# A change to a kernel

A Trainium2 kernel in raw Bass. Each change is traced through the code before it is run; then its result is given, and at the end why.

## The inputs

From the reference program:

~~~python
D_MODEL = 1024
BATCH = 1
SEQ = 1024
DEPTH = 2
GRID_W = 64
CTX_LEN = 256
HEAD_DIM = 64
Q_BLOCK = 128
WINDOW = 128
ROPE_THETA = 10000.0
RMS_EPS = 1e-6
GN_EPS = 64e-5
N_EVEN = (DEPTH + 1) // 2
N_ODD = DEPTH // 2
A_HEADS = D_MODEL // (2 * HEAD_DIM)
A_KV_HEADS = A_HEADS // 4
B_HEADS = D_MODEL // (2 * HEAD_DIM)
B_LORA = 64
A_WIDTH = A_HEADS * HEAD_DIM
A_KV_WIDTH = A_KV_HEADS * HEAD_DIM
B_WIDTH = B_HEADS * HEAD_DIM
B_PROJ = 3 * B_WIDTH + 4 * B_LORA
EVEN_IN = A_WIDTH + 2 * A_KV_WIDTH + B_PROJ + A_WIDTH + B_WIDTH
EVEN_MIX = A_WIDTH + B_WIDTH
C_HEADS = D_MODEL // HEAD_DIM
C_KV_HEADS = C_HEADS // 4
C_WIDTH = C_HEADS * HEAD_DIM
C_KV_WIDTH = C_KV_HEADS * HEAD_DIM
ODD_IN = C_WIDTH + 2 * C_KV_WIDTH + C_WIDTH
kernel_name = 'hybrid_dit_gqa_rwkv7_swa_prefix'
_drawn_inputs = setup_inputs
def setup_inputs(seed: int = 0) -> dict:
    key = jax.random.key(seed)
    ks = jax.random.split(key, 27)
    f32 = jnp.float32
    D = D_MODEL
    def nrm(k, shape, s):
        return jax.random.normal(k, shape, f32) * s
    return {
        'x': nrm(ks[0], (BATCH, SEQ, D), 1.0),
        'c': nrm(ks[1], (BATCH, D), 1.0),
        'ctx': nrm(ks[2], (BATCH, CTX_LEN, D), 1.0),
        'c_ctx': nrm(ks[3], (D,), 1.0),
        'w_mod': nrm(ks[4], (DEPTH, D, 3 * D), 0.5 * D ** -0.5),
        'b_mod': nrm(ks[5], (DEPTH, 3 * D), 0.01),
        'g_pre': 1.0 + nrm(ks[6], (DEPTH, D), 0.05),
        'g_post': 1.0 + nrm(ks[7], (DEPTH, D), 0.05),
        'w_in_even': nrm(ks[8], (N_EVEN, D, EVEN_IN), D ** -0.5),
        'w_out_even': nrm(ks[9], (N_EVEN, EVEN_MIX, D), EVEN_MIX ** -0.5),
        'qn_a': 1.0 + nrm(ks[10], (N_EVEN, HEAD_DIM), 0.05),
        'kn_a': 1.0 + nrm(ks[11], (N_EVEN, HEAD_DIM), 0.05),
        'mu_b': jax.random.uniform(ks[12], (N_EVEN, B_PROJ), f32, 0.1, 0.9),
        'w0_b': nrm(ks[13], (N_EVEN, 2, B_WIDTH), 0.5),
        'w2_b': nrm(ks[14], (N_EVEN, 2, B_LORA, B_WIDTH), B_LORA ** -0.5),
        'a0_b': nrm(ks[15], (N_EVEN, 2, B_WIDTH), 0.5),
        'a2_b': nrm(ks[16], (N_EVEN, 2, B_LORA, B_WIDTH), B_LORA ** -0.5),
        'kk_b': 0.85 + nrm(ks[17], (N_EVEN, B_WIDTH), 0.05),
        'ka_b': 1.0 + nrm(ks[18], (N_EVEN, B_WIDTH), 0.05),
        'rk_b': nrm(ks[19], (N_EVEN, B_HEADS, HEAD_DIM), 0.1),
        'gn_w_b': 1.0 + nrm(ks[20], (N_EVEN, B_WIDTH), 0.05),
        'gn_b_b': nrm(ks[21], (N_EVEN, B_WIDTH), 0.01),
        'w_in_odd': nrm(ks[22], (N_ODD, D, ODD_IN), D ** -0.5),
        'w_out_odd': nrm(ks[23], (N_ODD, C_WIDTH, D), C_WIDTH ** -0.5),
        'qn_c': 1.0 + nrm(ks[24], (N_ODD, HEAD_DIM), 0.05),
        'kn_c': 1.0 + nrm(ks[25], (N_ODD, HEAD_DIM), 0.05),
        'sink_c': nrm(ks[26], (N_ODD, C_HEADS), 0.5),
    }
def setup_inputs(seed=0):
    import zlib
    import numpy as np
    out = dict(_drawn_inputs(seed))
    spreads = {}
    factors = {'g_post': 2.842,
     'qn_a': 8.0,
     'kn_a': 8.0,
     'kk_b': 6.764,
     'ka_b': 2.721,
     'gn_w_b': 4.337,
     'gn_b_b': 8.0,
     'qn_c': 8.0,
     'kn_c': 8.0,
     'sink_c': 8.0}
    for name, (base, spread) in spreads.items():
        noise = np.random.default_rng([zlib.crc32(name.encode()), seed]).standard_normal(out[name].shape)
        drawn = base * np.exp(spread * noise) if base else spread * noise
        out[name] = __import__('jax').numpy.asarray(drawn.astype(out[name].dtype))
    for name, factor in factors.items():
        out[name] = (out[name] * factor).astype(out[name].dtype)
    return out
~~~

## The kernel

This version passes the check below. Parts that the changes do not touch are left out, as marked.

~~~python
from contextlib import ExitStack
import numpy as np
import concourse.bass as bass
from concourse import mybir
F32 = mybir.dt.float32
F32R = mybir.dt.float32r
ALU = mybir.AluOpType
ACT = mybir.ActivationFunctionType
AX = mybir.AxisListType.X
AXS = mybir.AxisListType.XY
P = 128
D = 1024
SEQ = 1024
CTX = 256
TOK = SEQ + CTX
NT = TOK // P
NTX = SEQ // P
NTC = CTX // P
KC = D // P
# ... lines 20 to 26 left out
BW = 512
PAIRS = BW // P
# ... lines 29 to 31 left out
NFC = BPROJ // P
# ... lines 33 to 35 left out
DECAY = float(np.exp(-0.5))
# ... lines 37 to 50 left out
def constant_tables():
# ... lines 52 to 72 left out
    parts.append(rot)
# ... lines 74 to 78 left out
    for turn, fixed in ((np.cos, 1.0), (np.sin, 0.0)):
        parts.append(np.concatenate([turn(ang).T[pair], np.full((P, CTX), fixed)], axis=1))
# ... lines 81 to 83 left out
class Stage:
    def __init__(self, nc, name):
        self.nc, self.name, self.stack, self.signals = nc, name, ExitStack(), []
    def sb(self, name, shape, dt=F32):
        return self.stack.enter_context(self.nc.sbuf_tensor(f"{self.name}_{name}", shape, dt))
    def ps(self, name, shape):
        return self.stack.enter_context(self.nc.psum_tensor(f"{self.name}_{name}", shape, F32))
    def sem(self, name):
        self.signals.append(self.nc.alloc_semaphore(f"{self.name}_{name}"))
# ... lines 93 to 101 left out
def loop(eng, n, body, peel=True):
# ... lines 103 to 107 left out
    elif n > start:
        with eng.Fori(start, n) as i:
            body(i)
def two_slots(eng, n, body):
# ... lines 112 to 114 left out
    if n >= 2:
        loop(eng, n // 2, pair)
# ... lines 117 to 125 left out
def projected(nc, name, l, src_x, src_ctx, g_pre, mod, w, jobs, gains, consts, mu=None, modulate=None, decay=None):
# ... lines 127 to 133 left out
    NU = len(units)
    kind = [jobs[j]["kind"] for j, _ in units]
    ends = {max(u for u in range(NU) if units[u][0] == j): j for j in range(len(jobs))}
    last_of = {j: u for u, j in ends.items()}
    def rank(kinds):
        return [sum(kind[k] in kinds for k in range(u)) for u in range(NU)]
# ... lines 140 to 142 left out
    xs_units = [u for u in range(NU) if kind[u] != "mix"]
    mix_rank = [sum(jobs[k]["kind"] == "mix" for k in range(j)) for j in range(len(jobs))]
    order = [("T", t) for t in range(4)]
    for item in (("U", 0), ("T", 4), ("U", 1), ("T", 5), ("T", 6), ("T", 7), ("U", 2), ("T", 8), ("U", 3), ("T", 9)):
        order.append(item)
    order += [("U", u) for u in range(4, NU + 4)]
    ropes = [u for u in range(NU) if kind[u] == "rope"]
    issued = [0, 0]
    rope_stored = []
    for u in ropes:
        rope_stored.append(issued[rope_rank[u] % 2])
        issued[rope_rank[u] % 2] += jobs[units[u][0]]["stores"] * 16
    index_of = {item: x for x, item in enumerate(order)}
    LATE = [(0, 2 * D), (1, 0), (1, D), (1, 2 * D)] if modulate else []
    LATE_AT, NWL, QW = 6, 3, D // 4
    SG = 256
    NSG, PT = TOK // SG, SG // P
    items = [x for b in range(PAIRS) for x in [("N", b, s) for s in range(NSG)] + [
        ("X", b, s, d) for s in range(NSG) for d in range(2)]] if decay else []
# ... lines 162 to 168 stand in the diff
        if not decay or what != "U":
            return range(0)
        return range(slot_of_unit[i], slot_of_unit[i + 1])
    def item(t):
        return items[t] if 0 <= t < len(items) else ("-",)
    def n_of(b, s, d):
        return (b * NSG + s) * 2 + d
    def q_of(b, s):
        return b * NSG + s
    with Stage(nc, name) as st:
        early = ExitStack()
        def early_sb(n, shape, dt=F32):
            return early.enter_context(nc.sbuf_tensor(f"{name}_{n}", shape, dt)) if decay else st.sb(n, shape, dt)
        if modulate:
            with nc.sbuf_tensor(f"{name}_wm", [P, KC, 2 * D], F32) as wm, nc.sbuf_tensor(f"{name}_bias", [P, 512], F32) as bias:
# ... lines 184 to 189 left out
        ident = st.sb("ident", [P, P])
        block1 = st.sb("block1", [P, P])
# ... lines 192 to 198 left out
        acc = [st.ps(f"acc{a}", [P, 512]) for a in range(NA)]
        aux = st.ps("aux", [P, 4, 512])
        if decay:
# ... lines 202 to 207 stand in the diff
            "low", "w_high", "w_low", "summed", "taken", "sig", "gated", "v_turned", "v_moved")
        (table_in, tabled, measured, h_rooted, h_squared, swapped, halved, refined, cosined, rotated, normed, split_hi,
         split_lo) = st.sems("table_in", "tabled", "measured", "h_rooted", "h_squared", "swapped", "halved", "refined",
# ... lines 211 to 222 left out
        if mu is not None:
# ... lines 224 to 228 left out
            half = st.sb("half", [P, NFC])
# ... lines 230 to 241 left out
        if decay:
# ... lines 243 to 245 left out
        if decay:
# ... lines 247 to 256 left out
        if decay:
            streams, wcs, vtok, bonus, w0, w2, a0, a2, k_k, k_a, r_k = decay
            rkvz = jobs[mix_jobs[0]]["dst"]
            carry = st.sb("carry", [P, 2, SG])
            tz, za = st.sb("tz", [P, TOK]), st.sb("za", [P, TOK])
            w2s, a2s = st.sb("w2s", [P, BW]), st.sb("a2s", [P, BW])
            w0h, a0h = st.sb("w0h", [P, 2, PAIRS]), st.sb("a0h", [P, 2, PAIRS])
# ... lines 264 to 270 stand in the diff
            falls = st.sb("falls", [P, 2, SG // CHUNK, CHUNK + 1])
            b_, bon = (st.sb(n, [P, SG]) for n in ("b_", "bon"))
            km = st.sb("km", [P, 2, 2, SG])
            streams_out = st.sb("streams_out", [P, 2, PT, 4 * P])
            vt_out = st.sb("vt_out", [P, PT, P])
            tot = st.sb("tot", [P, 2, 2, NT])
            (cleared, dc_in, z_in, tanhed, k_in, prepared, squared_k, squares_in, clamped, rooted_k, halved_k, newton, refined_k,
             unit, lora_w, lora_a, rate_t, rate_done, sig_done, summed_r, exp_to, exp_from, b_made, mixed_k,
             km_done, r_done, b_done, kd_done, a_done, bon_sum, bon_done, bon_stored, values_in, values_read, values_stored,
             totals) = st.sems(
                "cleared", "dc_in", "z_in", "tanhed", "k_in", "prepared", "squared_k", "squares_in", "clamped", "rooted_k",
                "halved_k", "newton", "refined_k", "unit", "lora_w", "lora_a", "rate_t", "rate_done", "sig_done", "summed_r",
                "exp_to", "exp_from", "b_made", "mixed_k", "km_done", "r_done", "b_done", "kd_done",
                "a_done", "bon_sum", "bon_done", "bon_stored", "values_in", "values_read", "values_stored", "totals")
            rkv_in, s_stored, tot_stored = (st.sems(f"{n}0", f"{n}1") for n in ("rkv_in", "s_stored", "tot_stored"))
        wv = w.rearrange("(k p) n -> p k n", p=P)
        def is_kind(u, which):
            return 0 <= u < NU and kind[u] == which
        def which_of(t):
            return 0 if t < NTX else 1
        def free_xs(eng, u):
            q = xs_rank[u]
            if q < 2:
                return
            v = xs_units[q - 2]
            if kind[v] == "rope":
                eng.wait_ge(measured, rope_rank[v] + 1)
                eng.wait_ge(cosined, rope_rank[v] + 1)
            elif kind[v] == "gate":
                eng.wait_ge(gated, gate_rank[v] + 1)
            else:
                eng.wait_ge(v_turned, value_rank[v] + 1)
# ... lines 303 to 306 left out
        with nc.Block() as block:
            @block.sync
            def _(sp):
# ... lines 310 to 318 left out
                if modulate:
# ... lines 320 to 324 left out
                    for q in range(4):
                        sp.dma_start(bias[32 * q:32 * q + 32], b_mod[0:1, q * 512:(q + 1) * 512].to_broadcast([32, 512])
# ... lines 327 to 330 left out
                sp.dma_start(ident[:], consts[:, C_ID:C_ID + P]).then_inc(ident_in, 16)
# ... lines 332 to 334 left out
                sp.dma_start(block1[:], consts[:, C_ONES:C_ONES + P]).then_inc(loaded, 16)
# ... lines 336 to 357 left out
                def load_z():
# ... lines 359 to 361 left out
                    sp.dma_start(tz[:], rkvz[12]).then_inc(z_in, 16)
                    sp.dma_start(za[:], rkvz[13]).then_inc(z_in, 16)
                    sp.dma_start(a2s[:], a2.rearrange("d r n -> (d r) n")).then_inc(dc_in, 16)
                    sp.dma_start(w2s[:], w2.rearrange("d r n -> (d r) n")).then_inc(dc_in, 16)
                    with nc.allow_non_contiguous_dma(reason="columns of 512 values"):
                        for dst, src in ((kkc, k_k), (kac, k_a), (rkc, r_k)):
                            sp.dma_start(dst[:], src.rearrange("(c p) -> p c", p=P)).then_inc(dc_in, 16)
                        for d in range(2):
                            sp.dma_start(w0h[:, d], w0[d].rearrange("(c p) -> p c", p=P)).then_inc(dc_in, 16)
                            sp.dma_start(a0h[:, d], a0[d].rearrange("(c p) -> p c", p=P)).then_inc(dc_in, 16)
                def load_keys(b):
                    stored_mix(2 + 3 * b)
                    if b >= 1:
                        sp.wait_ge(unit, b * NSG)
                    sp.dma_start(k_all[:], rkvz[PAIRS + b]).then_inc(k_in, 16)
                def load_rkv(q):
                    b, c0 = q // NSG, q % NSG * SG
# ... lines 379 to 388 left out
                if decay:
# ... lines 390 to 392 left out
                    for b in range(PAIRS):
                        done = unit_of(items.index(("N", b - 1, NSG - 1)) + 2) + 1 if b else 0
                        loads.append((max(CLEAR_AT + 1, ready(2 + 3 * b), done), 2, load_keys, (b,)))
                        for s_ in range(NSG):
                            q = q_of(b, s_)
                            free = unit_of(items.index(("X", (q - 2) // NSG, (q - 2) % NSG, 1)) + 2) + 1 if q >= 2 else 0
                            loads.append((max(CLEAR_AT + 1, ready(4 + 3 * b), free), 3, load_rkv, (q,)))
# ... lines 400 to 402 left out
            def _(act):
# ... lines 404 to 407 left out
                def first(t):
# ... lines 409 to 414 left out
                    act.activation(sq, x[:, s], ACT.Square, accum_out=ss[:, s:s + 1]).then_inc(squared, 1)
                    act.wait_ge(squared, t + 1)
                    act.activation(rt[:, s:s + 1], ss[:, s:s + 1], ACT.Sqrt, scale=1.0 / D, bias=eps[:]).then_inc(rooted, 1)
                def keep_high(t):
                    act.wait_ge(turned, t + 1)
                    act.activation(hi[:, :, t * P:(t + 1) * P], tr[t % 2], ACT.Copy).then_inc(high, 1)
                def read(u):
                    _, n = seg(u)
                    src = acc[u % NA][:, 0:n]
                    if kind[u] == "mix":
# ... lines 425 to 430 left out
                        act.activation(pad[:, m % 2, PADS[q]:PADS[q] + n], src, ACT.Copy).then_inc(taken, 1)
# ... lines 432 to 434 left out
                    to = xs[:, xs_rank[u] % 2, 0:n]
                    if kind[u] == "gate":
                        act.activation(to, src, ACT.Tanh, scale=0.5).then_inc(sig, 1)
                    elif kind[u] == "value":
                        act.activation(to, src, ACT.Copy).then_inc(taken, 1)
                    else:
                        act.activation(to, src, ACT.Copy)
                        act.activation(hsq[:, rope_rank[u] % 2, 0:n], src, ACT.Square).then_inc(taken, 1)
                def go_on(u):
                    _, n = seg(u)
                    if kind[u] == "rope":
# ... lines 446 to 449 left out
                        act.activation(hr[:, 0, 0:n], ms[:, 0:n], ACT.Abs_reciprocal_sqrt, scale=1.0 / HD, bias=eps[:]).then_inc(h_rooted, 1)
                        act.wait_ge(h_rooted, k + 1)
                        act.activation(hz[:, 0, 0:n], hr[:, 0, 0:n], ACT.Square, scale=(0.5 / HD) ** 0.5).then_inc(h_squared, 1)
                    else:
# ... lines 454 to 457 left out
                        act.activation(outs[:, s, 0:n], vt[:, 0:n], ACT.Copy).then_inc(v_moved, 1)
                def head_high(u):
# ... lines 460 to 464 left out
                    act.activation(hs[:, k % 2, 0:n], ho[:, 0:n], ACT.Copy).then_inc(split_hi, 1)
# ... lines 466 to 483 left out
                        act.wait_ge(l_summed, m - NWL + 1)
                    act.dma_start(wl[:, m % NWL], w_mod[lay][k * P:(k + 1) * P, col:col + D]).then_inc(wl_in[m % NWL], 16)
                def square_keys(b, s):
# ... lines 487 to 495 stand in the diff
                    if q >= 2:
                        act.wait_ge(refined_k, q - 1)
                    act.activation(root[:, q % 2], norm[:, q % 2], ACT.Abs_reciprocal_sqrt).then_inc(rooted_k, 1)
                    act.wait_ge(rooted_k, q + 1)
                    act.activation(khalf[:, q % 2], root[:, q % 2], ACT.Square, scale=0.5 ** 0.5).then_inc(halved_k, 1)
                def rates(b, s, d):
                    n, q = n_of(b, s, d), q_of(b, s)
                    h = n % 2
# ... lines 504 to 516 stand in the diff
                    act.activation(km[:, q % 2, d], sigs[:, n % 3], ACT.Identity, scale=kac[:, b:b + 1], bias=kan[:, b:b + 1]).then_inc(mixed_k, 1)
                def exponentials(b, s, d):
                    n = n_of(b, s, d)
                    h = n % 2
# ... lines 521 to 525 left out
                    act.activation(falls[:, d, :, 1 - d:CHUNK + 1 - d], cum[:, h].rearrange("p (c n) -> p c n", n=CHUNK), ACT.Exp,
                                   scale=-DECAY).then_inc(exp_to, 1)
                    act.wait_ge(exp_to, n + 1)
                    act.activation(cum[:, h], cum[:, h], ACT.Exp, scale=DECAY).then_inc(exp_from, 1)
                    if s == 0 and b >= 1:
                        act.wait_ge(tot_stored[d], b * 16)
                    act.activation(tot[:, d, :, s * PT:(s + 1) * PT].rearrange("p c t -> p t c"),
                                   falls[:, d, :, CHUNK * (1 - d)].rearrange("p (t c) -> p t c", c=2), ACT.Copy).then_inc(totals, 1)
                    if s == NSG - 1:
                        act.wait_ge(totals, n + 1)
                        act.dma_start(wcs[d][b], tot[:, d]).then_inc(tot_stored[d], 16)
                def values_out(b, s):
                    q = q_of(b, s)
# ... lines 539 to 545 stand in the diff
                def slot(t):
                    if t == 0:
                        act.wait_ge(z_in, 32)
                        act.wait_ge(dc_in, 144)
                        act.activation(tz[:], tz[:], ACT.Tanh).then_inc(tanhed, 1)
                        act.wait_ge(prepared, 5)
                        square_keys(0, 0)
                        square_keys(0, 1)
                    if item(t - 1)[0] == "X":
# ... lines 555 to 566 stand in the diff
                for what, i in order:
                    g, k = late(index_of[what, i] - 1)
                    if g is not None and k < KC and g * KC + k + NWL < len(LATE) * KC:
                        load_late(g * KC + k + NWL)
                    if what == "T":
                        if i + 2 < NT:
# ... lines 573 to 586 stand in the diff
                        act.wait_ge(tot_stored[d], PAIRS * 16)
            @block.gpsimd
            def _(pool):
# ... lines 590 to 624 left out
                def store_heads(u):
# ... lines 626 to 628 left out
                    for dst, part, rows_ in job_of(u)["to"](t0, n):
# ... lines 630 to 658 left out
                def store_streams(b, s, d):
                    n = n_of(b, s, d)
                    pool.wait_ge(r_done, n + 1)
                    pool.wait_ge(b_done, n + 1)
                    pool.wait_ge(kd_done, n + 1)
                    pool.wait_ge(a_done, n + 1)
                    pool.dma_start(streams[d][b][:, s * PT:(s + 1) * PT], streams_out[:, d]).then_inc(s_stored[d], 16)
                    if d == 1:
                        pool.wait_ge(bon_done, q_of(b, s) + 1)
                        pool.dma_start(bonus[b][:, s * SG:(s + 1) * SG], bon[:]).then_inc(bon_stored, 16)
                add(0)
                add(1)
                for what, i in order:
                    g, k = late(index_of[what, i])
                    if k == KC:
                        store_late(g)
                    if decay and what == "U" and i == CLEAR_AT:
                        clear()
                    if what == "T":
                        if i + 2 < NT:
                            add(i + 2)
                        continue
                    if is_kind(i - 1, "rope"):
                        cosines(i - 1)
                    if is_kind(i - 2, "rope"):
                        rotate(i - 2)
                    if is_kind(i - 1, "mix") and i - 1 in ends:
                        neighbours(ends[i - 1])
                    if is_kind(i - 2, "mix") and i - 2 in ends:
                        store_mix(ends[i - 2])
                    if is_kind(i - 2, "gate") or is_kind(i - 3, "value"):
                        for u in (i - 3, i - 2):
                            if is_kind(u, "value" if u == i - 3 else "gate"):
                                store_out(u)
                    if is_kind(i - 3, "rope"):
                        store_heads(i - 3)
                    for t in slots(what, i):
                        if item(t - 3)[0] == "X":
                            store_streams(*item(t - 3)[1:])
                n_mix = sum(job["kind"] == "mix" for job in jobs)
                n_out = sum(k in ("gate", "value") for k in kind)
                if mu is not None:
                    for s in range(2):
                        pool.wait_ge(m_stored[s], len(range(s, n_mix, 2)) * 32)
                for s in range(2):
# ... lines 704 to 706 left out
                if decay:
                    for d in range(2):
                        pool.wait_ge(s_stored[d], PAIRS * NSG * 16)
                    pool.wait_ge(bon_stored, PAIRS * NSG * 16)
            @block.vector
            def _(dve):
# ... lines 713 to 747 left out
                def mix_job(j):
# ... lines 749 to 755 left out
                    dve.scalar_tensor_tensor(mix[:, m % 2], near[:], half[:, b:b + 1], mix[:, m % 2], ALU.mult, ALU.add).then_inc(mixed, 1)
# ... lines 757 to 790 left out
                if modulate:
# ... lines 792 to 796 left out
                    dve.tensor_tensor(res[:], acc[0][:], bias[:], ALU.add).then_inc(m_added, 1)
                    split(0)
                    split(1)
                def add_late(g):
# ... lines 801 to 803 left out
                    dve.tensor_tensor(res[:, 0:QW], side[:, 0:QW], lbias[:, g], ALU.add).then_inc(l_added, 1)
                def prepare():
                    dve.wait_ge(dc_in, 144)
                    dve.tensor_scalar(kkn[:], kkc[:], -1.0, None, ALU.mult).then_inc(prepared, 1)
                    dve.tensor_scalar(kan[:], kac[:], -0.5, 1.0, ALU.mult, ALU.add).then_inc(prepared, 1)
                    dve.tensor_scalar(w0h[:], w0h[:], 0.5, None, ALU.mult).then_inc(prepared, 1)
                    dve.tensor_scalar(a0h[:], a0h[:], 0.5, None, ALU.mult).then_inc(prepared, 1)
# ... lines 811 to 813 left out
                    dve.wait_ge(cleared, 4)
                def clamp(b, s):
                    q = q_of(b, s)
# ... lines 817 to 823 stand in the diff
                    dve.wait_ge(halved_k, q + 1)
                    dve.tensor_tensor(norm[:, h], norm[:, h], khalf[:, h], ALU.mult).then_inc(newton, 1)
                    dve.wait_ge(newton, q + 1)
                    dve.scalar_tensor_tensor(norm[:, h], norm[:, h], -1.5, root[:, h], ALU.add, ALU.mult).then_inc(refined_k, 1)
                    dve.wait_ge(refined_k, q + 1)
                    if b >= 1:
                        dve.wait_ge(a_done, n_of(b - 1, s, 1) + 1)
                    dve.scalar_tensor_tensor(kk[:, cols], k_all[:, cols], kkn[:, b:b + 1], norm[:, h], ALU.mult, ALU.mult).then_inc(unit, 1)
                def sums(b, s, d):
# ... lines 833 to 839 left out
                    dve.tensor_tensor_scan(cum[:, h, back], carry[:, d, back], rate[:, h, back], 0.0, ALU.mult, ALU.add).then_inc(summed_r, 1)
                def products(b, s, d):
                    n, q, cols = n_of(b, s, d), q_of(b, s), slice(s * SG, (s + 1) * SG)
                    h, to, kept_ = n % 2, streams_out[:, d], rkv[:, q_of(b, s) % 2]
# ... lines 844 to 847 left out
                    def stream(f):
                        return to[:, :, f * P:(f + 1) * P].rearrange("p t (c n) -> p t c n", c=2)
                    def falling(first):
                        return falls[:, d, :, first:first + CHUNK].rearrange("p (t c) n -> p t c n", c=2)
                    dve.wait_ge(sig_done, n + 1)
# ... lines 853 to 855 left out
                    dve.scalar_tensor_tensor(b_[:], sigs[:, n % 3], 1.0, kk[:, cols], ALU.add, ALU.mult).then_inc(b_made, 1)
# ... lines 857 to 866 left out
                    dve.scalar_tensor_tensor(to[:, :, 2 * P:3 * P], by_tile(b_[:]), 0.5, by_tile(cum[:, h]), ALU.mult, ALU.mult).then_inc(b_done, 1)
                    dve.wait_ge(km_done, n + 1)
                    dve.tensor_tensor(to[:, :, 3 * P:4 * P], by_tile(km[:, q % 2, d]), by_tile(cum[:, h]), ALU.mult).then_inc(kd_done, 1)
                def bonus_of(b, s):
                    q = q_of(b, s)
                    if q >= 1:
                        dve.wait_ge(bon_stored, q * 16)
                    dve.tensor_tensor(bon[:], km[:, q % 2, 0], km[:, q % 2, 1], ALU.add).then_inc(bon_sum, 1)
                    dve.wait_ge(bon_sum, q + 1)
                    dve.scalar_tensor_tensor(bon[:], rkv[:, q % 2, 0], rkc[:, b:b + 1], bon[:], ALU.mult, ALU.mult).then_inc(bon_done, 1)
# ... lines 877 to 890 stand in the diff
                first(0)
                if not modulate:
                    split(0)
# ... lines 894 to 896 left out
                for what, i in order:
                    g, k = late(index_of[what, i])
                    if k == KC:
                        add_late(g)
                    if what == "T":
                        if i == 2:
                            gains_of(1)
                            if mu is not None:
                                dve.wait_ge(mu_in, 16)
                                dve.tensor_scalar(keep[:], mus[:], -1.0, 1.0, ALU.mult, ALU.add).then_inc(mu_done, 1)
                                dve.tensor_scalar(half[:], mus[:], 0.5, None, ALU.mult).then_inc(mu_done, 1)
                        if i + 2 < NT:
                            first(i + 2)
                        keep_low(i)
# ... lines 911 to 916 stand in the diff
                        split(ends[i - 1] + 2)
                    if is_kind(i - 1, "rope") and rope_rank[i - 1] == 0:
                        tables()
                    if is_kind(i - 2, "mix") and i - 2 in ends:
                        mix_job(ends[i - 2])
                    if is_kind(i - 2, "rope"):
                        refine(i - 2)
                    if is_kind(i - 3, "rope"):
# ... lines 925 to 932 stand in the diff
                    pe.wait_ge(silu, 1)
                    for k in range(KC):
                        pe.wait_ge(wm_in[k], 16)
# ... lines 936 to 940 left out
                def turn(t):
# ... lines 942 to 944 left out
                    for k in range(KC):
                        last = pe.transpose(tr[t % 2][:, k, :], xn[:, t % NX, k * P:(k + 1) * P], ident[:])
# ... lines 947 to 960 left out
                def measure(u):
# ... lines 962 to 967 left out
                    pe.matmul(ms[:, 0:n], block1[:], hsq[:, k % 2, 0:n], start=True, stop=True)
                    pe.matmul(sw[:, 0:n], rot[:, job_of(u)["which"]], xs[:, xs_rank[u] % 2, 0:n], start=True, stop=True).then_inc(measured, 1)
                def turn_back(u):
# ... lines 971 to 975 left out
                    for c in range(n // P):
                        last = pe.transpose(vt[:, c * P:(c + 1) * P], xs[:, xs_rank[u] % 2, c * P:(c + 1) * P], ident[:])
                    last.then_inc(v_turned, 1)
                def late_sums(g, k):
# ... lines 980 to 983 left out
                    for q in range(4):
                        last = pe.matmul(side[32 * q:32 * q + 32, 0:QW], sl[:, k, :], wl[:, m % NWL, q * QW:(q + 1) * QW],
                                         start=(k == 0), stop=(k == KC - 1))
# ... lines 987 to 1024 stand in the diff
                        turn_values(*item(t - 1)[1:3])
                for what, i in order:
                    if what == "T":
                        turn(i)
                    else:
                        for t in slots(what, i):
                            slot(t)
                        if i < NU:
# ... lines 1033 to 1037 left out
                    g, k = late(index_of[what, i])
                    if k is not None and k < KC:
                        late_sums(g, k)
def chunked_scan(nc, streams, wcs, vtok, consts, ydir):
    NU = 8
    NG = NT * 2
    ORDER = ([NTX, NTX + 1] + list(range(NTX)), [NTX + 1, NTX] + list(range(NTX))[::-1])
    with Stage(nc, "scan") as st:
        ident = st.sb("ident", [P, P])
# ... lines 1047 to 1052 left out
        V = [st.sb(f"V{s}", [P, 2, 2 * P]) for s in range(6)]
        RI = [st.sb(f"RI{s}", [P, NU, P]) for s in range(2)]
        LA = [st.sb(f"LA{s}", [P, NU, 2, HD]) for s in range(2)]
        LB = st.sb("LB", [P, NU, HD])
        DG = st.sb("DG", [P, NU, HD])
        AV = [st.sb(f"AV{s}", [P, NU, P]) for s in range(3)]
        off = [st.sb(f"off{s}", [P, LEVELS, NU, HD]) for s in range(2)]
        X = [st.sb(f"X{s}", [P, NU, HD]) for s in range(2)]
        XT = [st.sb(f"XT{s}", [P, NU, HD]) for s in range(3)]
        Y = [st.sb(f"Y{s}", [P, NU, HD]) for s in range(2)]
        PD = [st.sb(f"PD{s}", [P, NU, P]) for s in range(2)]
        YO = [st.sb(f"YO{s}", [P, 2, 4, HD]) for s in range(2)]
        EQ = [st.sb(f"EQ{s}", [P, NU, P]) for s in range(2)]
        U = [st.sb(f"U{s}", [P, NU, 2, P]) for s in range(4)]
        gram = st.ps("gram", [P, 2, 512])
        small = [st.ps(f"small{s}", [P, NU, HD]) for s in range(2)]
        wide = [st.ps(f"wide{s}", [P, NU, HD]) for s in range(2)]
# ... lines 1070 to 1082 left out
        def under_way(eng, period):
# ... lines 1084 to 1093 left out
        with nc.Block() as block:
            @block.sync
            def _(sp):
# ... lines 1097 to 1101 left out
                def load_values(j):
                    s, r = j % 6, j % 2
                    for d in range(2):
                        sp.dma_start(V[s][:, d], vtok[tile(j, d) * P:(tile(j, d) + 1) * P, 2 * r * P:2 * (r + 1) * P]
# ... lines 1106 to 1121 left out
                sp.dma_start(ident[:], consts[:, C_ID:C_ID + P]).then_inc(ident_in, 16)
# ... lines 1123 to 1164 left out
            def _(pool):
                pool.wait_ge(masks_in, 48)
                def masks(j):
# ... lines 1168 to 1172 left out
                    pool.tensor_tensor(DG[:], LB[:], lmask[:, 0:1, :].to_broadcast([P, NU, HD]), ALU.mult).then_inc(diagonal, 1)
# ... lines 1174 to 1186 left out
            def _(act):
                def turned_out(j, f):
# ... lines 1189 to 1194 left out
                    for c in range(2):
                        if f == 0:
                            to = AV[j % 3][half_of(1 - c), :, 0:HD]
                        else:
                            to = U[j % 4][half_of(c), :, f - 1, half_of(1 - c)]
# ... lines 1200 to 1208 left out
                def av(j):
                    act.wait_ge(av_in, j + 1)
                    act.activation(AV[j % 3][:, :, HD:P], gram[:, 0].rearrange("p (u n) -> p u n", u=NU), ACT.Copy).then_inc(av_read, 1)
                def first(j):
                    act.wait_ge(x0_in, j + 1)
                    act.activation(X[j % 2][:], small[j % 2][:], ACT.Copy).then_inc(x0_read, 1)
                def level(j, k):
                    s = j % 2
                    act.wait_ge(y_in[s], climbed(j, LEVELS, k + 1))
                    act.activation(Y[s][:], small[s][:], ACT.Copy).then_inc(y_read[s], 1)
                def p(j, x):
                    act.wait_ge(p_in, 2 * j + x + 1)
                    act.activation(PD[j % 2][:, 4 * x:4 * x + 4], (small, wide)[x][j % 2][:].rearrange("p (u a) n -> p u (a n)", a=2),
                                   ACT.Copy, scale=-1.0).then_inc(p_read, 1)
# ... lines 1223 to 1263 left out
            def _(dve):
# ... lines 1265 to 1277 left out
                def x_new(j, k):
                    s = j % 2
                    if k < LEVELS - 1:
# ... lines 1281 to 1283 left out
                        dve.tensor_tensor(X[s][:], X[s][:], small[s][:], ALU.subtract).then_inc(x_less[s], 1)
# ... lines 1285 to 1295 left out
                def read(j, x):
# ... lines 1297 to 1300 left out
                    for d in range(2):
                        half = half_of(1 - (x ^ d))
# ... lines 1303 to 1331 left out
            def _(pe):
# ... lines 1333 to 1349 left out
                def grams(j, d):
# ... lines 1351 to 1355 left out
                    for g in range(2):
                        for b in range(2):
                            for c in range(2):
                                for h in range(2):
                                    x = L[s][half_of(h), d, g].rearrange("p (f n) -> p f n", f=4)
                                    to = (g * 2 + b) * P
# ... lines 1362 to 1469 left out
                def z(j, x):
# ... lines 1471 to 1478 left out
                    for h in range(2):
                        for g in range(2):
                            for n in range(3):
                                for d in range(2):
                                    u, half = unit(h, d, g), half_of(x ^ d)
                                    for o in range(2):
                                        to, cols = sums[d][half_of(o), x, h * 2 + g, :], half_of(o)
# ... lines 1486 to 1538 left out
def attention(nc, name, qst, kst, vrows, consts, orows, ngroups, units, edge=None, sink=None, prepare=None):
    window = edge is not None
    UN, NTURN, NP_, NSLOT = len(units), 4, 6, 6
# ... lines 1542 to 1549 left out
    HW = HD + 1
# ... lines 1551 to 1561 left out
    with Stage(nc, name) as st:
        ident = st.sb("ident", [P, P])
# ... lines 1564 to 1567 left out
        V = st.sb("V", [P, NT, ngroups, HW])
# ... lines 1569 to 1603 left out
        with nc.Block() as block:
            @block.sync
            def _(sp):
                sp.dma_start(ident[:], consts[:, C_ID:C_ID + P]).then_inc(loaded, 16)
# ... lines 1608 to 1619 left out
                def load_group(g):
# ... lines 1621 to 1626 left out
                    sp.dma_start(V[:, :, g, 0:HD], vrows[:, g * HD:(g + 1) * HD].rearrange("(t p) n -> p t n", p=P)).then_inc(v_in[g], 16)
# ... lines 1628 to 1644 left out
            def _(pool):
# ... lines 1646 to 1648 left out
                if window:
                    pool.tensor_copy(eye[:], ident[:]).then_inc(rounded, 1)
# ... lines 1651 to 1657 left out
                pool.memset(V[:, :, :, HD:HW], 1.0).then_inc(filled, 1)
# ... lines 1659 to 1673 left out
            def _(act):
                act.wait_ge(loaded, 16 * NCONST)
                def exponent(s):
# ... lines 1677 to 1679 left out
                    act.activation(p[:, s % NP_], turned[s % NTURN][:], ACT.Exp, scale=SCALE).then_inc(expd, 1)
                def lower(i):
                    act.wait_ge(spread, i + 1)
                    act.activation(QM[HD:P, i % NSLOT], score[HD:P, 0], ACT.Copy).then_inc(lowered, 1)
                    if window:
# ... lines 1685 to 1687 left out
                        act.activation(se[:, i % NSLOT], sd[:, i % NSLOT], ACT.Exp, scale=SCALE).then_inc(sink_e, 1)
# ... lines 1689 to 1755 left out
            def _(pe):
# ... lines 1757 to 1763 left out
                def measure(i, q):
# ... lines 1765 to 1771 left out
                    if window:
# ... lines 1773 to 1776 left out
                        to = score[:, 0, 0:wide].rearrange("p (t n) -> p t n", n=P)
# ... lines 1778 to 1792 left out
                def turn(s):
                    i, k = unit_at(s)
                    g, slot, b = units[i]["group"], i % NSLOT, s % NTURN
                    cols = slice(tiles_of[i][k] * P, (tiles_of[i][k] + 1) * P)
                    if k == 0:
                        pe.wait_ge(filled, 2)
                        pe.wait_ge(qm_in[slot], (i // NSLOT + 1) * 16)
# ... lines 1800 to 1809 left out
                    pe.matmul(turned[b][:], KL[:, g, cols], QM[:, slot], start=False, stop=True).then_inc(turned_in, 1)
# ... lines 1811 to 1839 left out
def closing(nc, name, l, orows, gates, tiles, sides, w_hi, w_lo, consts, g_post, mod, rwkv=None):
    N = len(tiles)
# ... lines 1842 to 1844 left out
    with Stage(nc, name) as st:
        ident = st.sb("ident", [P, P])
# ... lines 1847 to 1887 left out
        with nc.Block() as block:
            @block.sync
            def _(sp):
# ... lines 1891 to 1909 left out
                sp.dma_start(ident[:], consts[:, C_ID:C_ID + P]).then_inc(loaded, 16)
# ... lines 1911 to 1935 left out
            def _(act):
                def square_heads(i):
# ... lines 1938 to 1940 left out
                    act.activation(bsum[:, i % 2], bank_b[:, i % 2], ACT.Copy).then_inc(bon_read, 1)
# ... lines 1942 to 1944 left out
                    act.activation(gsq[:], y[:, i % NL], ACT.Square).then_inc(gsquared, 1)
                def root_heads(i):
# ... lines 1947 to 1949 left out
                    act.activation(grt[:, i % 2], var[:, i % 2], ACT.Sqrt, scale=1.0 / HD, bias=eps[:, 1:2]).then_inc(grooted, 1)
                def keep_high(i):
# ... lines 1952 to 1954 left out
                    act.activation(hi[:, i % 2], ga[:, i % NG], ACT.Copy).then_inc(high, 1)
                def root(i):
# ... lines 1957 to 1962 left out
                    act.activation(y_sq[:], acc[s][:], ACT.Square, accum_out=ss[:, s:s + 1]).then_inc(squared, 1)
                    act.wait_ge(squared, i + 1)
                    act.activation(rt[:, s:s + 1], ss[:, s:s + 1], ACT.Sqrt, scale=1.0 / D, bias=eps[:, 0:1]).then_inc(rooted, 1)
# ... lines 1966 to 1976 left out
            def _(pool):
# ... lines 1978 to 2003 left out
                for s in range(2):
                    pool.wait_ge(stored[s], len(range(s, N, 2)) * 16)
            @block.vector
            def _(dve):
# ... lines 2008 to 2044 left out
                def scale(i):
# ... lines 2046 to 2113 left out
def hybrid_layers(nc, a, out):
# ... lines 2115 to 2134 left out
    def queries_to(qst, pair):
        g, r0 = 2 * pair // R, 2 * pair % R
        def to(t0, n):
# ... lines 2138 to 2141 left out
    def keys_to(kst, pair):
        def to(t0, n):
# ... lines 2144 to 2159 left out
    with nc.sbuf_tensor("sl", [P, KC, 32], F32) as sl:
# ... lines 2161 to 2209 left out
~~~

## The check

Each version is built for the chip and then run in the instruction-level simulator with its race detector on. The run must end, and the outputs must be finite and agree with the reference within bounds. A version can fail by a data race, a semaphore race, a deadlock, NaN or inf, wrong values, a read of memory that it has not written, or a refusal by the build. The simulator fills memory that was never written with NaN and refuses most reads of bytes that still belong to an earlier tile. The race detector takes semaphore waits and drains, with what follows from them, as order. Queue order serves between TensorE's matmuls and transposes, except in the row-tile case below; on another engine it does not order a compute instruction's write after an earlier compute instruction's read, whatever the distance. It also counts as data races, when nothing orders them, two engines on one PSUM bank and 32-partition quadrant, reads included; two matmuls from different row tiles of one tiling mode into one bank and quadrant; and two Pool instructions in which different Q7 cores both read or both write the same 16 partitions, the cores being counted from each operand's start partition. A wait on an engine's compute instruction covers its earlier compute instructions. Most reads of SBUF or PSUM bytes last written under another tensor's name are refused, padding included.

## Change 1, to the kernel above

~~~diff
--- before.py
+++ after.py
@@ -162,7 +162,7 @@
     CLEAR_AT, N_AT, FLUSH = 36, 38, 3
     slot_of_unit = [0] * (NU + 5)
     for u in range(NU + 5):
-        slot_of_unit[u] = max(0, u - N_AT) * (len(items) + FLUSH) // (NU + 4 - N_AT)
+        slot_of_unit[u] = min(len(items) + FLUSH, max(0, u - N_AT) * (len(items) + FLUSH) // (NU + 1 - N_AT))
     def late(x):
         return divmod(x - LATE_AT, KC + 1) if LATE and LATE_AT <= x < LATE_AT + len(LATE) * (KC + 1) else (None, None)
     def slots(what, i):
@@ -202,6 +202,9 @@
             side = st.ps("side", [P, 512])
         tr = [aux[:, 2 * s:2 * s + 2].rearrange("p a (k n) -> p (a k) n", n=P) for s in range(2)]
         ms, sw, vt = aux[:, 0], aux[:, 1], aux[:, 2]
+        sixth = [aux[:, a // 2, a % 2 * 256:a % 2 * 256 + 256] for a in range(6)]
+        w_sums, a_sums = sixth[0:3], sixth[3:6]
+        key_sums = [aux[:, 3, a * 256:a * 256 + 256] for a in range(2)]
         (loaded, ident_in, gp_in, readied, gained, squared, rooted, inverted, scaled, shifted, turned, high, low, w_high, w_low, summed,
          taken, sig, gated, v_turned, v_moved) = st.sems(
             "loaded", "ident_in", "gp_in", "readied", "gained", "squared", "rooted", "inverted", "scaled", "shifted", "turned", "high",
@@ -264,7 +267,8 @@
             kkc, kac, rkc, kan, kkn = (st.sb(n, [P, PAIRS]) for n in ("kkc", "kac", "rkc", "kan", "kkn"))
             halves = st.sb("halves", [P, 1])
             k_all, kk = st.sb("k_all", [P, TOK]), st.sb("kk", [P, TOK])
-            ksq, root, khalf, norm = (st.sb(n, [P, 2, SG]) for n in ("ksq", "root", "khalf", "norm"))
+            ksq = st.sb("ksq", [P, 3, SG])
+            root, khalf, norm = (st.sb(n, [P, 2, SG]) for n in ("root", "khalf", "norm"))
             rkv = st.sb("rkv", [P, 2, 3, SG])
             rate, cum = (st.sb(n, [P, 2, SG]) for n in ("rate", "cum"))
             sigs = st.sb("sigs", [P, 3, SG])
@@ -487,9 +491,9 @@
                     q = q_of(b, s)
                     if s == 0:
                         act.wait_ge(k_in, b * 16 + 16)
-                    if q >= 2:
-                        act.wait_ge(squares_in, q - 1)
-                    act.activation(ksq[:, q % 2], k_all[:, s * SG:(s + 1) * SG], ACT.Square, scale=kkc[:, b:b + 1]).then_inc(squared_k, 1)
+                    if q >= 3:
+                        act.wait_ge(squares_in, q - 2)
+                    act.activation(ksq[:, q % 3], k_all[:, s * SG:(s + 1) * SG], ACT.Square, scale=kkc[:, b:b + 1]).then_inc(squared_k, 1)
                 def root_keys(b, s):
                     q = q_of(b, s)
                     act.wait_ge(clamped, q + 1)
@@ -504,13 +508,13 @@
                     act.wait_ge(lora_w, n + 1)
                     if n >= 2:
                         act.wait_ge(summed_r, n - 1)
-                    act.activation(rate[:, h], aux[:, h, 0:SG], ACT.Tanh, scale=0.5, bias=w0h[:, d, b:b + 1]).then_inc(rate_t, 1)
+                    act.activation(rate[:, h], w_sums[n % 3], ACT.Tanh, scale=0.5, bias=w0h[:, d, b:b + 1]).then_inc(rate_t, 1)
                     act.wait_ge(rate_t, n + 1)
                     act.activation(rate[:, h], rate[:, h], ACT.Identity, scale=0.5, bias=halves[:]).then_inc(rate_done, 1)
                     act.wait_ge(lora_a, n + 1)
                     if n >= 3:
                         act.wait_ge(b_made, n - 2)
-                    act.activation(sigs[:, n % 3], aux[:, 2, 0:SG], ACT.Tanh, scale=0.5, bias=a0h[:, d, b:b + 1]).then_inc(sig_done, 1)
+                    act.activation(sigs[:, n % 3], a_sums[n % 3], ACT.Tanh, scale=0.5, bias=a0h[:, d, b:b + 1]).then_inc(sig_done, 1)
                     act.wait_ge(sig_done, n + 1)
                     if q >= 2:
                         act.wait_ge(bon_sum, q - 1)
@@ -539,7 +543,7 @@
                     act.wait_ge(values_in, q + 1)
                     if q >= 1:
                         act.wait_ge(values_stored, q * 16)
-                    act.activation(vt_out[:].rearrange("p t n -> p (t n)"), side[:, 0:SG], ACT.Copy).then_inc(values_read, 1)
+                    act.activation(vt_out[:].rearrange("p t n -> p (t n)"), side[:, q % 2 * SG:(q % 2 + 1) * SG], ACT.Copy).then_inc(values_read, 1)
                     act.wait_ge(values_read, q + 1)
                     act.dma_start(vtok[s * SG:(s + 1) * SG].rearrange("(t p) n -> p t n", p=P)[:, :, b * P:(b + 1) * P], vt_out[:]
                                   ).then_inc(values_stored, 16)
@@ -555,12 +559,12 @@
                         exponentials(*item(t - 1)[1:])
                     if item(t + 1)[0] == "X":
                         rates(*item(t + 1)[1:])
-                    if item(t - 1)[0] == "N":
-                        root_keys(*item(t - 1)[1:])
+                    if item(t - 2)[0] == "N":
+                        root_keys(*item(t - 2)[1:])
                     if item(t + 2)[0] == "N":
                         square_keys(*item(t + 2)[1:])
-                    if item(t - 2)[0] == "X" and item(t - 2)[3] == 1:
-                        values_out(*item(t - 2)[1:3])
+                    if item(t - 3)[0] == "X" and item(t - 3)[3] == 1:
+                        values_out(*item(t - 3)[1:3])
                 if LATE:
                     for m in range(NWL):
                         load_late(m)
@@ -573,14 +577,14 @@
                             first(i + 2)
                         keep_high(i)
                         continue
+                    for t in slots(what, i):
+                        slot(t)
                     if 0 <= i - 1 < NU:
                         read(i - 1)
                     if is_kind(i - 3, "rope"):
                         head_high(i - 3)
                     if is_kind(i - 2, "rope") or is_kind(i - 2, "value"):
                         go_on(i - 2)
-                    for t in slots(what, i):
-                        slot(t)
                 if decay:
                     act.wait_ge(values_stored, PAIRS * NSG * 16)
                     for d in range(2):
@@ -817,7 +821,7 @@
                     dve.wait_ge(squares_in, q + 1)
                     if q >= 2:
                         dve.wait_ge(unit, q - 1)
-                    dve.tensor_scalar(norm[:, q % 2], aux[:, 3, 0:SG], 1e-24, None, ALU.max).then_inc(clamped, 1)
+                    dve.tensor_scalar(norm[:, q % 2], key_sums[q % 2], 1e-24, None, ALU.max).then_inc(clamped, 1)
                 def unit_keys(b, s):
                     q, cols = q_of(b, s), slice(s * SG, (s + 1) * SG)
                     h = q % 2
@@ -877,14 +881,14 @@
                 def slot(t):
                     if t == 0:
                         prepare()
-                    if item(t - 2)[0] == "N":
-                        unit_keys(*item(t - 2)[1:])
+                    if item(t - 3)[0] == "N":
+                        unit_keys(*item(t - 3)[1:])
                     if item(t - 2)[0] == "X":
                         products(*item(t - 2)[1:])
                         if item(t - 2)[3] == 1:
                             bonus_of(*item(t - 2)[1:3])
-                    if item(t)[0] == "N":
-                        clamp(*item(t)[1:])
+                    if item(t - 1)[0] == "N":
+                        clamp(*item(t - 1)[1:])
                     if item(t)[0] == "X":
                         sums(*item(t)[1:])
                 gains_of(0)
@@ -911,6 +915,8 @@
                         continue
                     if mu is not None and i == 1:
                         dve.wait_ge(mu_done, 2)
+                    for t in slots(what, i):
+                        slot(t)
                     if is_kind(i - 1, "gate"):
                         gate(i - 1)
                     if i - 1 in ends and ends[i - 1] + 2 < len(jobs):
@@ -925,8 +931,6 @@
                         head_low(i - 3)
                     if is_kind(i - 2, "rope"):
                         norm_heads(i - 2)
-                    for t in slots(what, i):
-                        slot(t)
             @block.tensor
             def _(pe):
                 if modulate:
@@ -987,38 +991,37 @@
                     last.then_inc(l_summed, 1)
                 def squares(b, s):
                     q = q_of(b, s)
-                    if q >= 1:
-                        pe.wait_ge(clamped, q)
+                    if q >= 2:
+                        pe.wait_ge(clamped, q - 1)
                     pe.wait_ge(squared_k, q + 1)
-                    pe.matmul(aux[:, 3, 0:SG], block1[:], ksq[:, q % 2], start=True, stop=True).then_inc(squares_in, 1)
+                    pe.matmul(key_sums[q % 2], block1[:], ksq[:, q % 3], start=True, stop=True).then_inc(squares_in, 1)
                 def lora_of_w(b, s, d):
                     n, half = n_of(b, s, d), slice(d * HD, (d + 1) * HD)
-                    if n >= 2:
-                        pe.wait_ge(rate_t, n - 1)
-                    pe.matmul(aux[:, n % 2, 0:SG], w2s[half, b * P:(b + 1) * P], tz[half, s * SG:(s + 1) * SG], start=True, stop=True
+                    if n >= 3:
+                        pe.wait_ge(rate_t, n - 2)
+                    pe.matmul(w_sums[n % 3], w2s[half, b * P:(b + 1) * P], tz[half, s * SG:(s + 1) * SG], start=True, stop=True
                               ).then_inc(lora_w, 1)
                 def lora_of_a(b, s, d):
                     n, half = n_of(b, s, d), slice(d * HD, (d + 1) * HD)
-                    if n >= 1:
-                        pe.wait_ge(sig_done, n)
-                    pe.matmul(aux[:, 2, 0:SG], a2s[half, b * P:(b + 1) * P], za[half, s * SG:(s + 1) * SG], start=True, stop=True
+                    if n >= 3:
+                        pe.wait_ge(sig_done, n - 2)
+                    pe.matmul(a_sums[n % 3], a2s[half, b * P:(b + 1) * P], za[half, s * SG:(s + 1) * SG], start=True, stop=True
                               ).then_inc(lora_a, 1)
                 def turn_values(b, s):
                     q = q_of(b, s)
-                    if q >= 1:
-                        pe.wait_ge(values_read, q)
+                    if q >= 2:
+                        pe.wait_ge(values_read, q - 1)
                     pe.wait_ge(rkv_in[q % 2], (q // 2 + 1) * 16)
                     for c in range(PT):
-                        last = pe.transpose(side[:, c * P:(c + 1) * P], rkv[:, q % 2, 2, c * P:(c + 1) * P], ident[:])
+                        last = pe.transpose(side[:, q % 2 * SG + c * P:q % 2 * SG + (c + 1) * P], rkv[:, q % 2, 2, c * P:(c + 1) * P], ident[:])
                     last.then_inc(values_in, 1)
                 def slot(t):
                     if t == 0:
                         pe.wait_ge(tanhed, 1)
                         squares(0, 0)
-                    if item(t + 2)[0] == "X":
-                        lora_of_w(*item(t + 2)[1:])
-                    if item(t + 1)[0] == "X":
-                        lora_of_a(*item(t + 1)[1:])
+                    if item(t + 3)[0] == "X":
+                        lora_of_w(*item(t + 3)[1:])
+                        lora_of_a(*item(t + 3)[1:])
                     if item(t + 1)[0] == "N":
                         squares(*item(t + 1)[1:])
                     if item(t - 1)[0] == "X" and item(t - 1)[3] == 1:
~~~

### Trace

1. The diff, hunk by hunk.
- `slot_of_unit`: steeper slot distribution, capped at `len(items) + FLUSH`.
- PSUM names: `sixth` cuts aux banks 0 to 2 into 256-column halves, giving `w_sums` and `a_sums`. `key_sums` is the two halves of aux bank 3.
- `ksq`: two slots to three. `root`, `khalf` and `norm` stay at two.
- `square_keys`: modulus 3, wait `squares_in >= q - 1` becomes `q - 2`.
- `rates`: reads `w_sums[n % 3]` and `a_sums[n % 3]`.
- `values_out`: reads half `q % 2` of `side`.
- ACT slot: `root_keys` from t-1 to t-2, `values_out` from t-2 to t-3. Slots now run before `read`.
- DVE `clamp`: reads `key_sums[q % 2]`. `unit_keys` moves to t-3, `clamp` to t-1. Slots run earlier in the iteration.
- PE: `squares` waits `clamped >= q - 1` from q = 2. `lora_of_w` and `lora_of_a` wait for n - 2 from n = 3. `turn_values` waits `values_read >= q - 1` from q = 2. Both lora matmuls are issued at item t+3.

2. Slot table. With 1280 tokens and SG = 256, NSG = 5. PAIRS = 4, so each pair has 5 N items and 10 X items, 60 in all, and 63 slots with the flush. The cap keeps `slot_of_unit` at 63. Its last entry, u = NU + 4, is 63 through the `min`, and u = NU + 1 already reaches it, so every slot is run once. The value of NU depends on left-out jobs.

3. Banks. Each `sixth` is 256 fp32 columns, 1024 bytes, half of a 2 KiB bank.
- bank 0: `w_sums[0]`, `w_sums[1]`
- bank 1: `w_sums[2]`, `a_sums[0]`
- bank 2: `a_sums[1]`, `a_sums[2]`
- bank 3: `key_sums[0]`, `key_sums[1]`

All matmuls cover 128 output partitions, hence all quadrants. The byte ranges do not overlap. `start=True` clears the bits of the neighbouring half, but no group stays open across matmuls, so its data stands. The Trainium skill's PSUM page says that the collision unit is the bank and the 32-partition quadrant, even for disjoint columns. Safety of the halves therefore needs an order between a PE write and a read of the other half.

4. `squares` against `clamp`, first trips. At PE slot 0, `squares(0, 0)` runs, then `squares` of item 1 (q = 1). For q = 1 `if q >= 2` is false, leaving only `pe.wait_ge(squared_k, q + 1)`, that is 2. ACT issues `square_keys(0, 0)` and `square_keys(0, 1)` in its slot 0. Neither waits on a clamp, since `q >= 3` is false. The PE write of `key_sums[1]` is thus independent of any DVE progress past `prepare`.

5. The reader: DVE slot 1 runs `clamp` for item 0. It waits `squares_in >= 1` and reads `key_sums[0]` in bank 3. That wait covers the q = 0 matmul, not the q = 1 matmul. Could another DVE wait before it cover q = 1? DVE slot 0 has `prepare`, which waits for `dc_in` and `cleared` in its printed lines. With t = 0, `unit_keys`, `products` and `clamp` have negative items, and `sums` sees an N item. Between the two slots stand at most the unit helpers. Their bodies are partly left out; the next trip gives a second test.

6. Middle N trip, q = 2. PE slot 1 waits `clamped >= 1` and `squared_k >= 3`, then writes `key_sums[0]`. DVE `clamp` of q = 1 reads `key_sums[1]` at slot 2 after `squares_in >= 2`. The PE wait orders only the clamp of q = 0. `squared_k >= 3` comes from ACT slot 0 (item 2), also without the q = 1 clamp. In the other direction, `squares_in >= 2` does not include the third matmul. Before the change `clamped >= q` was 2 here, exactly the read of q = 1. That edge is gone. The same happens for q = 3 against the clamp of q = 2, at consecutive slots.

7. `lora_of_w` against `rates`. n = 0 is item 5. PE writes n at slot item - 3, ACT reads at slot item - 1. Take n = 3, item 8: PE slot 5 waits `rate_t >= 1` and writes `w_sums[0]`, bank 0. ACT reads n = 1 (item 6), `w_sums[1]`, bank 0, in the same slot 5, after `lora_w >= 2`. `rate_t >= 1` covers only the read of n = 0, and `lora_w >= 2` covers only the writes of n = 0 and 1. PE slot 5 has no other wait on an ACT read of n = 1: item 6 is X, so `squares` is skipped, and `item(4)` is N, so `turn_values` is skipped. These two accesses stand in the same slot on both engines, and ACT slots come before that iteration's `read`. Preceding ACT waits in the slot: `exponentials` is skipped since item 4 is N. No printed edge joins the pair.

8. Could the interleaved projection units supply it? ACT reads unit i-1 after its slots, and the PE projects unit i after its slots. An ACT wait for a unit before its slot 5 lies in an earlier iteration and reaches unit i-2 only, so it covers no PE slot of iteration i. The reverse edge, an acc buffer being free, reaches `read` of `u - NA`, several units back. Neither closes the pair of step 7.

9. `a_sums` and `side`. n = 2 writes `a_sums[2]` in bank 2 with no wait; ACT reads `a_sums[1]` for n = 1 after `lora_a >= 2`. Same exposure. `turn_values` at q writes one half of `side` having waited `values_read >= q - 1`, while `values_out` of q - 1 reads the other half. Its slot distance is two items, so other edges may order part of it; it is secondary.

10. Deadlock question. PE slot t needs ACT slot t-1 (`rate_t`, `sig_done`, `squared_k`) and DVE `clamp` of item t-1, in DVE slot t. DVE slot t needs PE slot t-2 and ACT slot t-1. ACT slot t needs `clamped` of item t-2 (DVE slot t-1), `lora_w` of item t+1 (PE slot t-2), and `b_made` of item t-2 (DVE slot t). There is no cycle among these.

11. Slots of `ksq`, `norm` and `kk`. `ksq[q % 3]` is rewritten after `squares_in >= q - 2`, which covers the matmul of q - 3. `norm` is guarded by `unit >= q - 1`, `root` by `refined_k >= q - 1`. `kk` for item 4 is written at DVE slot 7, and `products` of item 5 comes after `unit_keys` in that slot, reading segment 0, written at slot 3. These close. `ksq` grows 1024 bytes per partition; the total cannot be formed. `rates` and `clamp` read one PSUM operand each, which is legal.

12. Forecast. Values and waits per half look consistent, so no hang or wrong number is foreseen. The halved banks lose the order that whole-bank buffers had. The first exposed pair is the PE write of `key_sums[(q + 1) % 2]` against the DVE clamp of q in aux bank 3. The pair in bank 0 at slot 5 follows. Both are expected to be reported as PSUM bank conflicts.

Verdict before the run: it fails with a data race (chance of passing: 5 in 100).

### Result

The version failed with a data race.

~~~text
PsumBankConflict: PSUM bank conflict (core 0): DVE READ(in0_aux) and the earlier PE WRITE(in0_aux) both use PSUM bank 6, partitions 0-31, and nothing orders them: the earlier instruction is PE instruction #1194 and engine DVE is only synchronized with PE instructions through #1193.
Prior Instruction I-5621 :  PE Matmult wait:S[in0_squared_k]>=2 out=[dt.float32@in0_aux_set+1792:[[2048, 128], [1, 256]]] in=[dt.float32@in0_ksq_set+256:[[768, 128], [1, 256]], dt.float32@in0_block1_set:[[128, 128], [1, 128]]] start_tensor_calc=True stop_tensor_calc=True tile_size=(128, 128) tile_position=(0, 0)  update:S[in0_squares_in]++1
Current Instruction I-2946 : DVE TensorScalarPtr wait:S[in0_squares_in]>=1 out=[dt.float32@in0_norm_set:[[512, 128], [1, 256]]] in=[dt.float32@in0_aux_set+1536:[[2048, 128], [1, 256]], 0.000000000000000000000001] op0=AluOpType.max reverse0=False op1=AluOpType.bypass reverse1=False apply_transpose=False is_tensor_scalar_addr=False is_scalar_tensor_tensor=False is_tensor_tensor_scan=False negate_second_output=False  update:S[in0_clamped]++1
~~~

## Trying a fix

Step 5: PE #1194 writes `key_sums[1]`; DVE, synchronized through #1193, reads `key_sums[0]`, both bank 6. Steps 7 and 9 show the sibling slips. A bank needs one write-read turn. Likely also, Pool's slot after `store_mix` deadlocks with DVE slots now before `mix_job`.

~~~diff
--- before.py
+++ after.py
@@ -204,5 +204,5 @@
         ms, sw, vt = aux[:, 0], aux[:, 1], aux[:, 2]
         sixth = [aux[:, a // 2, a % 2 * 256:a % 2 * 256 + 256] for a in range(6)]
-        w_sums, a_sums = sixth[0:3], sixth[3:6]
+        w_sums, a_sums = sixth[0::2], sixth[1::2]
         key_sums = [aux[:, 3, a * 256:a * 256 + 256] for a in range(2)]
         (loaded, ident_in, gp_in, readied, gained, squared, rooted, inverted, scaled, shifted, turned, high, low, w_high, w_low, summed,
@@ -507,4 +507,5 @@
                     h = n % 2
                     act.wait_ge(lora_w, n + 1)
+                    act.wait_ge(lora_a, n + 1)
                     if n >= 2:
                         act.wait_ge(summed_r, n - 1)
@@ -683,4 +684,7 @@
                             add(i + 2)
                         continue
+                    for t in slots(what, i):
+                        if item(t - 3)[0] == "X":
+                            store_streams(*item(t - 3)[1:])
                     if is_kind(i - 1, "rope"):
                         cosines(i - 1)
@@ -697,7 +701,4 @@
                     if is_kind(i - 3, "rope"):
                         store_heads(i - 3)
-                    for t in slots(what, i):
-                        if item(t - 3)[0] == "X":
-                            store_streams(*item(t - 3)[1:])
                 n_mix = sum(job["kind"] == "mix" for job in jobs)
                 n_out = sum(k in ("gate", "value") for k in kind)
@@ -992,6 +993,6 @@
                 def squares(b, s):
                     q = q_of(b, s)
-                    if q >= 2:
-                        pe.wait_ge(clamped, q - 1)
+                    if q >= 1:
+                        pe.wait_ge(clamped, q)
                     pe.wait_ge(squared_k, q + 1)
                     pe.matmul(key_sums[q % 2], block1[:], ksq[:, q % 3], start=True, stop=True).then_inc(squares_in, 1)
@@ -999,5 +1000,5 @@
                     n, half = n_of(b, s, d), slice(d * HD, (d + 1) * HD)
                     if n >= 3:
-                        pe.wait_ge(rate_t, n - 2)
+                        pe.wait_ge(sig_done, n - 2)
                     pe.matmul(w_sums[n % 3], w2s[half, b * P:(b + 1) * P], tz[half, s * SG:(s + 1) * SG], start=True, stop=True
                               ).then_inc(lora_w, 1)
@@ -1010,6 +1011,6 @@
                 def turn_values(b, s):
                     q = q_of(b, s)
-                    if q >= 2:
-                        pe.wait_ge(values_read, q - 1)
+                    if q >= 1:
+                        pe.wait_ge(values_read, q)
                     pe.wait_ge(rkv_in[q % 2], (q // 2 + 1) * 16)
                     for c in range(PT):
~~~

Keys and values now alternate write and read. Each n gets one bank for both lora sums: ACT reads after `lora_a`, and n + 3 writes after `sig_done`, which also orders the alternating row tiles. The matmuls stay at item t+3. PE slot t waits for DVE slot t+1 and ACT slot t, neither needing the unit PE holds back. Pool's slots lead its iteration, as on DVE. Left-out waits and the SP load positions remain the risk. Chance of passing: 77 in 100.

The patched version passed the check.

The run confirms that the patched version, not run on a chip, orders every bank. The waits cure the fault. They give up overlap between a write and the reading of the other half for key sums and values, whose second halves now buy none; the three lora buffers and the issue at item t+3 stay. Moving Pool's slots guessed at left-out waits and was not tested alone, so the deadlock it names is unproven.

## Why change 1 failed

The rule is that order is owed per PSUM bank and 32-partition quadrant, in both directions: a reader waits for every write already issued into the bank, and the next write waits for that reader. It comes from the Trainium skill's PSUM page, which says that two engines meeting in one bank and quadrant raise `PSUM_COLLISION`, disjoint columns included, and that colliding reads mostly return wrong data. Before the change, `pe.wait_ge(clamped, q)` gave that order for the key sums. A chip would be harmed whenever the two overlap in time (not run).

The trace in hindsight. The forecast was right; steps 4 and 5 decided it. Step 5 left the unit helpers open, and the message settles that they add no order.

One false step, 9: "Its slot distance is two items". Within one `b`, `turn_values` of q and `values_out` of q - 1 fall in the same numbered slot, for q = 1 both in slot 9, so no distance helps that `side` pair.

Step 3 asks for order only between a PE write and a read. Bank 0 also took `w_sums[0]` for n = 0 from partitions 0-63 and `w_sums[1]` for n = 1 from 64-127, two row tiles with no printed wait that orders the second write after the first. Giving each n one bank, written again only after `sig_done`, removes this pair too.

Step 8 rests partly on left-out projection waits, and step 10 leaves Pool out. The pairs of steps 6, 7 and 9 were not run to a report; the patched version orders those of step 6 and the `side` pair of step 9, and puts the two accesses of each lora pair of steps 7 and 9 in different banks.

To carry over. When one PSUM buffer becomes two slots inside the same 2 KiB bank and its reuse wait is loosened by one trip, check each write against the other engine's read of the neighbouring slot: the order is needed per bank and quadrant, not per byte range. Check also whether the two slots are written from different row tiles.
